# A change to a kernel

A Trainium2 kernel in raw Bass. Each change is traced through the code before it is run; then its result is given, and at the end why.

## The reference

~~~python
import jax, jax.numpy as jnp
from jax import lax
import numpy as np
D_MODEL = 1024
BATCH = 1
SEQ = 1024
DEPTH = 1
HG_HEADS = 8
HG_KEY = 128
HG_VAL = D_MODEL // HG_HEADS
HG_FDIM = HG_HEADS * HG_KEY
HG_VDIM = HG_HEADS * HG_VAL
HG_CHUNK = 64
ATT_GROUPS = ((128, 1), (512, 4), (2048, 16))
N_GROUPS = 3
ATT_HEADS = 8
ATT_HEAD_DIM = 64
ATT_DIM = ATT_HEADS * ATT_HEAD_DIM
ROPE_THETA = 10000.0
N_BRANCH = 2
NORM_EPS = 1e-6
IN_SIZES = (HG_FDIM, HG_FDIM, HG_VDIM, HG_VDIM, 3 * N_GROUPS * ATT_DIM, ATT_DIM, N_BRANCH * D_MODEL)
IN_COLS = HG_FDIM * 2 + HG_VDIM * 2 + 3 * N_GROUPS * ATT_DIM + ATT_DIM + N_BRANCH * D_MODEL
IN_SPLITS = (HG_FDIM, 2 * HG_FDIM, 2 * HG_FDIM + HG_VDIM, 2 * HG_FDIM + 2 * HG_VDIM,
             2 * HG_FDIM + 2 * HG_VDIM + 3 * N_GROUPS * ATT_DIM,
             2 * HG_FDIM + 2 * HG_VDIM + 3 * N_GROUPS * ATT_DIM + ATT_DIM)
kernel_name = "hybrid_hgrn2_dilated_attn_gated_merge"
def rmsnorm(x, w):
    xf = x.astype(jnp.float32)
    y = xf * lax.rsqrt(jnp.mean(xf * xf, axis=-1, keepdims=True) + NORM_EPS)
    return (y * w.astype(jnp.float32)).astype(x.dtype)
def rope_tables(positions, dim):
    inv_freq = ROPE_THETA ** (-jnp.arange(0, dim, 2, dtype=jnp.float32) / dim)
    ang = positions.astype(jnp.float32)[..., None] * inv_freq
    return jnp.cos(ang), jnp.sin(ang)
def apply_rope(t, cos, sin):
    c = cos[:, :, None, None, :]
    s = sin[:, :, None, None, :]
    t1, t2 = jnp.split(t, 2, axis=-1)
    return jnp.concatenate([t1 * c - t2 * s, t2 * c + t1 * s], axis=-1)
def hgrn2_chunked(q, k, logf, v):
    B, S, H, K = q.shape
    V = v.shape[-1]
    C = HG_CHUNK
    nC = S // C
    def chunks(t):
        return t.reshape(B, nC, C, H, t.shape[-1]).transpose(1, 0, 3, 2, 4)
    causal = jnp.tril(jnp.ones((C, C), dtype=bool))
    def step(state, xs):
        qc, kc, gc, vc = xs
        b = jnp.cumsum(gc, axis=2)
        diff = b[:, :, :, None, :] - b[:, :, None, :, :]
        decay = jnp.exp(jnp.where(causal[:, :, None], diff, -jnp.inf))
        scores = jnp.einsum('bhtk,bhtsk,bhsk->bhts', qc, decay, kc)
        o = (jnp.einsum('bhts,bhsv->bhtv', scores, vc)
             + jnp.einsum('bhtk,bhkv->bhtv', qc * jnp.exp(b), state))
        b_last = b[:, :, -1:, :]
        state = (jnp.exp(b_last)[:, :, 0, :, None] * state
                 + jnp.einsum('bhsk,bhsv->bhkv', kc * jnp.exp(b_last - b), vc))
        return state, o
    s0 = jnp.zeros((B, H, K, V), jnp.float32)
    _, o = lax.scan(step, s0, (chunks(q), chunks(k), chunks(logf), chunks(v)))
    return o.transpose(1, 0, 3, 2, 4).reshape(B, S, H, V)
def dilated_window_attention(q, k, v, window, dilation):
    B, S, H, E = q.shape
    n = window // dilation
    M = S // dilation
    nblk = -(-M // n)
    Mp = nblk * n
    def to_residue(t):
        t = t.reshape(B, M, dilation, H, E).transpose(0, 2, 3, 1, 4)
        return jnp.pad(t, ((0, 0), (0, 0), (0, 0), (0, Mp - M), (0, 0)))
    def key_blocks(t):
        t = jnp.pad(t, ((0, 0), (0, 0), (0, 0), (n, 0), (0, 0))).reshape(B, dilation, H, nblk + 1, n, E)
        return jnp.concatenate([t[:, :, :, :-1], t[:, :, :, 1:]], axis=-2)
    qb = to_residue(q).reshape(B, dilation, H, nblk, n, E)
    kb = key_blocks(to_residue(k))
    vb = key_blocks(to_residue(v))
    s = jnp.einsum('brhcqe,brhcke->brhcqk', qb, kb) * (E ** -0.5)
    i = jnp.arange(n)[:, None]
    j = jnp.arange(2 * n)[None, :]
    dist = i + n - j
    c = jnp.arange(nblk)[:, None, None]
    valid = (dist >= 0) & (dist <= n) & (c * n - n + j >= 0)
    s = jnp.where(valid, s, -jnp.inf)
    m = jnp.max(s, axis=-1)
    p = jnp.exp(s - m[..., None])
    l = jnp.sum(p, axis=-1)
    o = jnp.einsum('brhcqk,brhcke->brhcqe', p, vb)
    def back(t):
        rest = t.shape[5:]
        t = t.reshape(B, dilation, H, Mp, *rest)[:, :, :, :M]
        t = jnp.moveaxis(t, 3, 1)
        return t.reshape(B, S, H, *rest)
    return back(o), back(m), back(l)
def hybrid_layer(x, cos, sin, norm_w, w_in, lb, hgrn_norm_w, w_branch_a, w_branch_b, w_out):
    B, S, _ = x.shape
    h = rmsnorm(x, norm_w)
    z = h @ w_in
    hq, hf, hi, hg, aqkv, ag, gates = jnp.split(z, IN_SPLITS, axis=-1)
    f = lb + (1.0 - lb) * jax.nn.sigmoid(hf.astype(jnp.float32))
    shp = (B, S, HG_HEADS, HG_KEY)
    q_a = jax.nn.silu(hq.astype(jnp.float32)).reshape(shp)
    o_a = hgrn2_chunked(q_a, (1.0 - f).reshape(shp), jnp.log(f).reshape(shp),
                        hi.astype(jnp.float32).reshape(B, S, HG_HEADS, HG_VAL))
    o_a = rmsnorm(o_a, hgrn_norm_w) * jax.nn.silu(hg.astype(jnp.float32)).reshape(B, S, HG_HEADS, HG_VAL)
    y_a = o_a.reshape(B, S, HG_VDIM).astype(x.dtype) @ w_branch_a
    aqkv = aqkv.astype(jnp.float32).reshape(B, S, 3, N_GROUPS, ATT_HEADS, ATT_HEAD_DIM)
    q_b = apply_rope(aqkv[:, :, 0], cos, sin)
    k_b = apply_rope(aqkv[:, :, 1], cos, sin)
    v_b = aqkv[:, :, 2]
    outs, maxes, dens = [], [], []
    for g, (window, dilation) in enumerate(ATT_GROUPS):
        o_g, m_g, l_g = dilated_window_attention(q_b[:, :, g], k_b[:, :, g], v_b[:, :, g], window, dilation)
        outs.append(o_g)
        maxes.append(m_g)
        dens.append(l_g)
    ms = jnp.stack(maxes)
    wts = jnp.exp(ms - jnp.max(ms, axis=0))
    den = jnp.sum(wts * jnp.stack(dens), axis=0)
    num = jnp.sum(wts[..., None] * jnp.stack(outs), axis=0)
    o_b = (num / den[..., None]).reshape(B, S, ATT_DIM) * jax.nn.silu(ag.astype(jnp.float32))
    y_b = o_b.astype(x.dtype) @ w_branch_b
    g_a, g_b = jnp.split(jax.nn.sigmoid(gates), N_BRANCH, axis=-1)
    merged = g_a * y_a + g_b * y_b
    return x + merged @ w_out
def setup_inputs(seed: int = 0) -> dict:
    key = jax.random.key(seed)
    ks = jax.random.split(key, 12)
    x = jax.random.normal(ks[0], (BATCH, SEQ, D_MODEL), jnp.float32)
    offsets = jax.random.randint(ks[1], (BATCH, 1), 0, 4096, dtype=jnp.int32)
    positions = offsets + jnp.arange(SEQ, dtype=jnp.int32)[None, :]
    norm_w = 1.0 + 0.02 * jax.random.normal(ks[2], (DEPTH, D_MODEL), jnp.float32)
    w_in = jax.random.normal(ks[3], (DEPTH, D_MODEL, IN_COLS), jnp.float32) * D_MODEL ** -0.5
    lb_logits = 0.5 * jax.random.normal(ks[4], (DEPTH + 1, HG_FDIM), jnp.float32)
    hgrn_norm_w = 1.0 + 0.02 * jax.random.normal(ks[5], (DEPTH, HG_VAL), jnp.float32)
    w_branch_a = jax.random.normal(ks[6], (DEPTH, HG_VDIM, D_MODEL), jnp.float32) * HG_VDIM ** -0.5
    w_branch_b = jax.random.normal(ks[7], (DEPTH, ATT_DIM, D_MODEL), jnp.float32) * ATT_DIM ** -0.5
    w_out = jax.random.normal(ks[8], (DEPTH, D_MODEL, D_MODEL), jnp.float32) * D_MODEL ** -0.5
    final_norm_w = 1.0 + 0.02 * jax.random.normal(ks[9], (D_MODEL,), jnp.float32)
    return {"x": x, "positions": positions, "norm_w": norm_w, "w_in": w_in, "lb_logits": lb_logits,
            "hgrn_norm_w": hgrn_norm_w, "w_branch_a": w_branch_a, "w_branch_b": w_branch_b,
            "w_out": w_out, "final_norm_w": final_norm_w}
def reference(x, positions, norm_w, w_in, lb_logits, hgrn_norm_w, w_branch_a, w_branch_b, w_out, final_norm_w):
    cos, sin = rope_tables(positions, ATT_HEAD_DIM)
    lower_bounds = jnp.cumsum(jax.nn.softmax(lb_logits.astype(jnp.float32), axis=0), axis=0)
    for layer in range(DEPTH):
        x = hybrid_layer(x, cos, sin, norm_w[layer], w_in[layer], lower_bounds[layer], hgrn_norm_w[layer],
                         w_branch_a[layer], w_branch_b[layer], w_out[layer])
    return rmsnorm(x, final_norm_w)
_drawn_inputs = setup_inputs
def setup_inputs(seed=0):
    import zlib
    import numpy as np
    out = dict(_drawn_inputs(seed))
    spreads = {}
    factors = {'norm_w': 5.93, 'lb_logits': 3.166, 'hgrn_norm_w': 23.616, 'final_norm_w': 8.113}
    for name, (base, spread) in spreads.items():
        noise = np.random.default_rng([zlib.crc32(name.encode()), seed]).standard_normal(out[name].shape)
        drawn = base * np.exp(spread * noise) if base else spread * noise
        out[name] = __import__('jax').numpy.asarray(drawn.astype(out[name].dtype))
    for name, factor in factors.items():
        out[name] = (out[name] * factor).astype(out[name].dtype)
    return out
~~~

## The kernel

This version passes the check below. Parts that the changes do not touch are left out, as marked.

~~~python
import numpy as np
from contextlib import ExitStack
import concourse.bass as bass
from concourse import mybir
P = 128
D_MODEL = 1024
SEQ = 1024
KT = D_MODEL // P
HEADS = 8
NB = SEQ // P
HALF = SEQ // 2
GROUPS = 3
DILATIONS = (1, 4, 16)
PAIRS = 4
EDIM = 64
# ... lines 16 to 25 left out
NEG = -1e30
ROPE_THETA = 10000.0
TINY = 2.0 ** -64
def chunk_columns():
# ... lines 30 to 34 left out
    cols = []
# ... lines 36 to 45 left out
def shape_constants():
# ... lines 47 to 55 left out
    own = np.where(i >= s, 0.0, NEG)
    after = np.where(s >= i, 0.0, NEG)
    same = np.where((i >= s) & (i // 64 == s // 64), 0.0, NEG)
    mask = np.concatenate([own, after, own, same, same.T], 1).astype(np.float32)
# ... lines 60 to 68 left out
def build(nc, d, out):
# ... lines 70 to 74 left out
    with ctx:
        sem = lambda name: ctx.enter_context(nc.semaphore(name))
        top = [0]
        def place(name, shape, dt=f32):
            n = int(np.prod(shape[1:])) * {f32: 4, f32r: 4, i32: 4, bf16: 2, u8: 1}[dt]
            t = nc.alloc_sbuf_tensor_at(name, shape, dt, offset=top[0])
            top[0] += (n + 31) // 32 * 32
            assert top[0] <= nc.sbuf_usable_end // 32 * 32, (name, top[0])
            return t
        top[0] = (nc.sbuf_base + 31) // 32 * 32
        ident = place("ident", [P, P])
# ... lines 86 to 90 left out
        raw = place("raw", [P, 4, HALF])
# ... lines 92 to 96 left out
        mix_at = top[0]
        mix = place("mix", [P, 4, HALF])
        top[0] = mix_at
# ... lines 100 to 106 stand in the diff
        top[0] = phase_base
        x_in = place("x_in", [P, NB, D_MODEL])
        top[0] = phase_base + 84 * 1024
# ... lines 110 to 114 left out
        hs_hi, hs_lo = ([place(f"hs_{part}{n}", [P, KT // 2, HALF], f32r) for n in (1, 2, 4)] for part in ("hi", "lo"))
        top[0] = phase_base + 24 * 1024
        hs_sum = [place(f"hs_sum{n}", [P, KT // 2, HALF]) for n in (1, 2, 4)]
# ... lines 118 to 123 left out
        k_lv = [place(f"k_lv{s}", [P, HALF]) for s in range(2)]
        gate = [place("gate0", [P, SEQ])]
        hs3_at = top[0]
        hs3 = place("hs3", [P, KT // 2, HALF])
        top[0] = hs3_at
        gate.append(place("gate1", [P, SEQ]))
# ... lines 130 to 160 left out
        q_two, q_sh, k_two, k_sh = ([[None, None] for _ in range(GROUPS)] for _ in range(4))
        sides = {"q_two": q_two, "q_sh": q_sh, "k_two": k_two, "k_sh": k_sh}
        def place_side(name, g, h):
            sides[name][g][h] = place(f"{name}{g}{h}", [P, SEQ], f32r if g < 2 else f32)
        for name, g, h in (("q_two", 0, 0), ("q_two", 1, 0), ("q_two", 0, 1), ("q_sh", 0, 0), ("q_sh", 0, 1), ("q_two", 1, 1), ("q_sh", 1, 0),
                           ("q_sh", 1, 1), ("k_two", 0, 0), ("k_two", 0, 1), ("k_sh", 0, 0), ("k_sh", 0, 1), ("k_two", 1, 0), ("k_two", 1, 1),
                           ("k_sh", 1, 0)):
# ... lines 168 to 170 left out
        zz.append(place("zz1", [P, SEQ]))
# ... lines 172 to 174 left out
        pt_at = top[0]
        pt = [place(f"pt{s}", [P, HALF]) for s in range(2)]
        acc = [place(f"acc{h}", [P, SEQ]) for h in range(2)]
# ... lines 178 to 183 stand in the diff
        top[0] = pt_at
        r_den = place("r_den", [P, SEQ])
# ... lines 186 to 193 left out
        ob_hi = place("ob_hi", [P, PAIRS, SEQ], f32r)
        ob_lo = place("ob_lo", [P, PAIRS, SEQ], f32r)
# ... lines 196 to 209 left out
        pa, pb, pc = (ctx.enter_context(nc.psum_tensor(n, [P, 2, HALF], f32)) for n in ("pa", "pb", "pc"))
# ... lines 211 to 225 left out
        mask_done = sem("mask_done")
# ... lines 227 to 247 left out
        rows_in = [sem(f"rows_in{g}") for g in range(GROUPS)]
        ag_stored, ag_loaded = sem("ag_stored"), sem("ag_loaded")
# ... lines 250 to 256 stand in the diff
        br_hi_done, br_lo_done = sem("br_hi_done"), sem("br_lo_done")
        g_loaded = [sem(f"g_loaded{s}") for s in range(2)]
# ... lines 259 to 267 left out
        ACT_SQUARES, DVE_SQUARES = (0, 2, 6, 7), (1, 3, 4, 5)
        first = lambda i: isinstance(i, int) and i == 0
        def value(eng, v):
            return v if isinstance(v, int) else eng.to_reg(v)
        UNITS = [(g, h, m) for g in range(GROUPS) for h in range(2) for m in range(4 if g < 2 else 2)]
        N_UNITS = len(UNITS)
        UNIT_SLOTS = {1: (0,), 2: (1, 2, 3), 3: (4, 5), 4: (6, 7), 5: (8, 9), 6: (10, 11), 7: (12, 13), 8: (14, 15),
                      9: (16, 17), 10: (18, 19)}
        SUM_AFTER = [1, 3, 5, 7, 9, 11, 13, 15, 16, 17, 18, 19]
# ... lines 277 to 283 stand in the diff
        N_FACTOR = 1 + len(SPANS)
        SPAN_AT = (0, 0, 512, 768, 896, 960, 992, 1008)
        MAX_SLOTS = {8 + u: ((u // 4, u % 4),) for u in range(8)} | {16: ((2, 0), (2, 1))}
        N_MAX = 2 * GROUPS * NB
        max_count = lambda u: 2 * u if u <= 16 else 32 + 4 * (u - 16)
        def branch_tiles(n):
# ... lines 290 to 295 stand in the diff
            if g == 0:
                return [(c, 256 * (c - 2 * m), 2 if c < NB - 1 else 1) for c in (2 * m, 2 * m + 1)]
            if g == 1:
                return [(2 * m, 0, 2), (2 * m + 1, 256, 1)]
            return [(4 * m + c, P * c, 1) for c in range(4)]
# ... lines 301 to 312 left out
        early_half, late_half = slice(0, HALF), slice(HALF, SEQ)
# ... lines 314 to 326 left out
        def bank(p, role):
# ... lines 328 to 344 left out
        def _(sp):
            def load_w(n, s, src):
                sp.dma_start(w_stage[s][:, 0:src.shape[1], :], src).then_inc(w_loaded[s], 16)
# ... lines 348 to 383 left out
            def hgrn(i):
                for p in range(HG_PAIRS):
                    load_raw(pair(i, p), 0)
                    if p == 0 and not (isinstance(i, int) and i == 1):
                        made = value(sp, i - 1)
                        sp.wait_ge(const_in, 32)
                        sp.wait_ge(gb_in, made)
                        sp.dma_start(gate_d[1, bass.ds(i - 2, 1)].rearrange("a p t -> (a p) t"), gate[1][:]).then_inc(gate_stored[1], 16)
                    load_raw(pair(i, p), 1)
                    if p == 1:
                        made = value(sp, i)
                        sp.wait_ge(const_in, 32)
                        sp.wait_ge(ga_in, made)
                        sp.dma_start(gate_d[0, bass.ds(i, 1)].rearrange("a p t -> (a p) t"), gate[0][:]).then_inc(gate_stored[0], 16)
                    if p == 2:
                        made = value(sp, i)
                        sp.wait_ge(const_in, 32)
                        sp.wait_ge(oa_done, made)
# ... lines 402 to 410 left out
            sp.dma_start(pos_in[:].bitcast(i32), d["positions"].to_broadcast([P, SEQ])).then_inc(pos_loaded, 16)
# ... lines 412 to 415 left out
            def load_stage(n, s):
                if isinstance(n, int) and n >= N_IN:
# ... lines 418 to 422 left out
                    sp.dma_start(w_stage[s][:, 0:src.shape[1], :], src).then_inc(w_loaded[s], 16)
# ... lines 424 to 437 left out
            def attention(i, prev, cur):
                for c in range(AT_CHUNKS):
# ... lines 440 to 458 left out
                    if cur and c == 9:
                        if isinstance(i, int) and i == PAIRS - 1:
                            sp.wait_ge(rope_sum, 6 * PAIRS)
# ... lines 462 to 474 left out
                        if prev:
                            kept = value(sp, 16 * i)
                            sp.wait_ge(const_in, 32)
                            sp.wait_ge(ob_stored, kept)
                        sp.dma_start(m_rows[:], m_d[bass.ds(i, 1)].rearrange("a (h g b) q -> (a h) g (b q)", h=2, g=GROUPS)).then_inc(m_loaded, 16)
                        rows_to_queries(i)
                    if cur and 1 <= c <= 6:
# ... lines 482 to 487 left out
                        elif prev:
                            kept = value(sp, 16 * i)
                            sp.wait_ge(const_in, 32)
                            sp.wait_ge(ag_stored, kept)
# ... lines 492 to 511 left out
            for t in range(2, N_BR - 1):
                if t >= 4:
                    sp.wait_ge(br_lo_done, t - 3)
                if t == 2:
                    sp.wait_ge(avt_made, 3 * PAIRS)
                if t == 3:
                    sp.wait_ge(m_stored, 16 * PAIRS)
# ... lines 519 to 550 left out
            sp.dma_start(fnw[:], d["final_norm_w"].to_broadcast([P, D_MODEL])).then_inc(fnw_loaded, 16)
# ... lines 552 to 555 left out
            sp.dma_start(out[P * (NB - 1):, HALF:], yy[:, NB - 1, HALF:]).then_inc(out_stored, 16)
            sp.wait_ge(out_act, 1)
            sp.dma_start(out[P * (NB - 1):, 0:HALF], yy[:, NB - 1, 0:HALF]).then_inc(out_stored, 16)
            sp.wait_ge(out_stored, 16 * NB + 16)
        @block.gpsimd
        def _(pool):
# ... lines 562 to 564 left out
            pool.wait_ge(xt_made, 2 * KT)
            for m in range(6):
                src = level_in[:, P * m:P * (m + 1)].rearrange("p (a c) -> p a c", a=1).to_broadcast([P, 4, P])
# ... lines 568 to 574 stand in the diff
            def pad(part, what):
                pads[0] += 1
                nc.gpsimd.memset(part, what).then_inc(padded, 1)
# ... lines 578 to 582 left out
            def pad_group(g):
                for h in range(2):
                    other, row = slice(EDIM * (1 - h), EDIM * (2 - h)), slice(EDIM * (1 - h), EDIM * (1 - h) + 1)
                    as_f32 = lambda ap: ap.bitcast(f32) if g < 2 else ap
                    if g < 2:
                        pad(as_f32(q_sh[g][h][other, :]), 0.0)
                    pad(as_f32(k_sh[g][h][other, :]), 0.0)
                    pad(as_f32(k_sh[g][h][row, :]), 1.0)
            pool.wait_ge(oa_done, HEADS)
            pad_group(0)
            pool.wait_ge(oa_stored, 16 * HEADS)
# ... lines 594 to 604 stand in the diff
                k, hf = u % KT, u // KT
                if u >= 4:
                    pe.wait_ge(h_lo_done, u - 3)
                for t in range(4):
                    last = nc.tensor.transpose((pa, pb)[u // 2 % 2][:, u % 2, P * t:P * (t + 1)],
                                               x_in[:, 4 * hf + t, P * k:P * (k + 1)], ident[:])
                last.then_inc(xt_made, 1)
            def keep_running(times):
                wide = inv128[:].rearrange("p (a c) -> p a c", a=1).to_broadcast([P, 4, P])
                for _ in range(times):
# ... lines 615 to 619 left out
            for t in range(4):
# ... lines 621 to 623 left out
                for k in range(4):
                    last = nc.tensor.transpose((pa, pb)[k // 2][:, k % 2, P * t:P * (t + 1)], x_in[:, t, P * k:P * (k + 1)], ident[:])
# ... lines 626 to 671 left out
            def product(i, p, u):
# ... lines 673 to 693 left out
                opens = u in (0, 1, 3)
# ... lines 695 to 827 left out
            def maxima_of_both(i, m):
# ... lines 829 to 834 left out
                for blk, at, _ in max_queries(2, m):
                    cols = slice(P * blk, P * blk + P)
                    for h in range(2):
                        rows = slice(EDIM * h, EDIM * (h + 1))
                        last = nc.tensor.matmul(max_bank(i, 2, m)[:, h, at:at + P], q_hi2[h][rows, cols], k_hi2[rows, cols], start=True, stop=True)
                        if blk == 4 * m + 3:
                            last.then_inc(mx_made, 1)
            def scores_t(i, u):
                g, h, m = UNITS[u]
                base = (i - 1) * N_UNITS
# ... lines 845 to 849 left out
                if u >= 2:
                    pe.wait_ge(pt_done, base + u - 1)
                pe.wait_ge(qk_lo_done, i * 4)
                pe.wait_ge(q_dupped, i * 4)
                pe.wait_ge(k_copied, i * 4)
                pe.wait_ge(padded, PADS)
# ... lines 856 to 875 stand in the diff
                        bank = (blk + q) // 4
                        opens = (blk + q) % 4 == 0 and q == (1 if g == 0 and blk else 0)
                        closes = (blk + q) % 4 == 3 and q == 0
                        if opens:
                            k = (2 * g + h) * 2 + bank
# ... lines 881 to 887 stand in the diff
                    c = slot // 2
                    if first(i):
                        for part_of in range(2):
                            project(N_HG + c, c % 2, slot % 2, range(4 * part_of, 4 * part_of + 4))
                            hgrn_tail(HEADS, slot, part_of == 0)
# ... lines 893 to 896 left out
                            pe.wait_ge(ms_ln, 2 * HEADS)
                        if slot == 9:
                            pe.wait_ge(on_done, HEADS)
# ... lines 900 to 908 stand in the diff
                            if 3 <= slot < 7:
                                branch(0, 0, hf, (slot - 3,))
                            elif slot == 12:
# ... lines 912 to 914 left out
                    if cur:
                        for g, m in MAX_SLOTS.get(slot, ()):
# ... lines 917 to 921 left out
                    if cur and slot == 17:
                        maxed, summed = value(pe, i * N_MAX + N_MAX), value(pe, i * N_SUMS)
# ... lines 924 to 927 left out
                        nc.tensor.transpose(pc[0:2 * GROUPS * NB, 0, 0:P], m_all[:], ident[:]).then_inc(mt_made, 1)
# ... lines 929 to 955 left out
            pe.wait_ge(mask_done, MASKS)
# ... lines 957 to 993 left out
            pe.wait_ge(ob_taken, N_SUMS * PAIRS)
# ... lines 995 to 1005 left out
        def _(act):
            act.wait_ge(lb_step, 3)
            nc.scalar.activation(lb[:, 1:3, :], lb[:, 1:3, :], ACT.Exp).then_inc(lb_step, 1)
# ... lines 1009 to 1036 left out
            def take(n, hf, dst, func, **kw):
                act.wait_ge(z_made[hf], n + 1)
                src = pc[:, hf, :] if isinstance(n, int) and n == 1 else z_ps[hf][:]
                nc.scalar.activation(dst[:, HALF * hf:HALF * (hf + 1)], src, func, **kw).then_inc(z_taken[hf], 1)
# ... lines 1041 to 1141 left out
            def round_sums(n, half):
                act.wait_ge(hs_step, HS_STEPS)
                ks = slice(2 * half, 2 * half + 2)
                if n < 3:
                    nc.scalar.activation(hs_hi[n][:, ks, :], hs_sum[n][:, ks, :], ACT.Copy).then_inc(hs_hi_done, 1)
                else:
                    act.wait_ge(h_saved, 32)
                    act.wait_ge(z_made[1], N_HG)
                    nc.scalar.activation(h_hi[:, ks, late_half], hs3[:, ks, :], ACT.Copy).then_inc(hs_hi_done, 1)
# ... lines 1151 to 1157 left out
            def norm_ln(i, hf):
                act.wait_ge(ms_made, i * 2 - 1 + hf)
                nc.scalar.activation(o_rs[:, HALF * hf:HALF * (hf + 1)], ms_bank(i, hf), ACT.Ln, bias=col[:, 2:3]).then_inc(ms_ln, 1)
            def norm_exp(i):
                act.wait_ge(ms_ln, i * 2)
                nc.scalar.activation(o_rs[:], o_rs[:], ACT.Exp, scale=-0.5).then_inc(ors_done, 1)
# ... lines 1164 to 1182 left out
            for slot in range(2 * HG_CHUNKS):
# ... lines 1184 to 1187 left out
                if slot == 6:
                    act.wait_ge(mask_done, MASKS)
# ... lines 1190 to 1242 left out
                        next_f(i)
            hgrn(1)
            with act.Fori(2, HEADS) as i:
                hgrn(i)
            def unit_exps(i, slot):
# ... lines 1248 to 1256 stand in the diff
                    n = N_HG + i * AT_CHUNKS + c
                    if cur and hf == 0:
# ... lines 1259 to 1276 left out
                    if cur and 4 <= slot <= 10 and hf == 0:
                        j = (slot - 4) // 2
                        act.wait_ge(rope_sum, i * 6 + j + 1)
                        if prev:
                            act.wait_ge(st_made, (i - 1) * N_UNITS + (8, 16)[j // 2])
                        for h in range(2):
                            rows = slice(EDIM * h, EDIM * (h + 1))
                            nc.scalar.activation((q_two, k_two)[j % 2][j // 2][h][rows, :], zz[j % 2][rows, :], ACT.Copy).then_inc(qk_hi_done, 1)
                    if cur and slot == 14:
                        act.wait_ge(rope_sum, i * 6 + 5)
                        for h in range(2):
                            rows = slice(EDIM * h, EDIM * (h + 1))
                            nc.scalar.activation(q_hi2[h][rows, :], q_sh[2][h][rows, :], ACT.Copy).then_inc(q2_rounded, 1)
                    if cur and slot in (15, 17, 19):
                        g = (slot - 15) // 2
                        act.wait_ge(avt_made, i * 3 + g + 1)
                        for b in range(2):
                            dst = vb[:, g, 4 * b:4 * b + 4, :].rearrange("p c (x e) -> p c x e", e=EDIM)[:, :, 0:3:2, :]
                            nc.scalar.activation(dst, pb[:, b, :].rearrange("p (c x e) -> p c x e", c=4, x=2), ACT.Copy).then_inc(av_taken, 1)
                    if cur:
                        if c < 6:
# ... lines 1298 to 1309 left out
                            if slot in (4, 8):
                                j = (slot - 4) // 2
                                act.wait_ge(qk_hi_done, i * 8 + 2 * j + 2)
                                for h in range(2):
                                    own, other = slice(EDIM * h, EDIM * (h + 1)), slice(EDIM * (1 - h), EDIM * (2 - h))
                                    nc.scalar.activation(q_two[j // 2][h][other, :], q_two[j // 2][h][own, :].bitcast(f32), ACT.Copy).then_inc(q_dupped, 1)
                            if slot in (6, 10):
                                j = (slot - 4) // 2
                                act.wait_ge(qk_hi_done, i * 8 + 2 * j + 2)
                                for h in range(2):
                                    rows = slice(EDIM * h, EDIM * (h + 1))
                                    nc.scalar.activation(k_sh[j // 2][h][rows, :], k_two[j // 2][h][rows, :].bitcast(f32), ACT.Copy).then_inc(k_copied, 1)
# ... lines 1322 to 1347 left out
                    if prev and slot == (14 if cur else 13):
# ... lines 1349 to 1352 left out
                        nc.scalar.activation(r_den[:], r_den[:], ACT.Exp, scale=-1.0).then_inc(den_done, 1)
# ... lines 1354 to 1365 left out
            def branch_hi(t):
                if t == 0:
                    act.wait_ge(z_made[1], N_IN)
                if t == HEADS:
                    act.wait_ge(st_made, (PAIRS - 1) * N_UNITS + 16)
                if t == N_BR - 1:
                    act.wait_ge(ob_done, 2 * PAIRS)
# ... lines 1373 to 1432 left out
            nc.scalar.activation(yy[:, t, 0:HALF], yy[:, t, 0:HALF], ACT.Copy, scale=o_stat[:, 2, t:t + 1]).then_inc(out_act, 1)
        @block.vector
        def _(dve):
# ... lines 1436 to 1440 left out
            def lower_bound():
                dve.wait_ge(lb_step, 4)
                nc.vector.tensor_tensor(lb[:, 3, :], lb[:, 1, :], lb[:, 2, :], ALU.add).then_inc(lb_step, 1)
# ... lines 1444 to 1448 left out
                nc.vector.tensor_scalar(lb[:, 5, :], lb[:, 4, :], -1.0, 1.0, ALU.mult, ALU.add).then_inc(lb_step, 1)
# ... lines 1450 to 1457 left out
            def square(t):
# ... lines 1459 to 1462 left out
                nc.vector.tensor_tensor_reduce(out=ff[:], in0=x_in[:, t, :], in1=x_in[:, t, :], scale=1.0, scalar=0.0,
                                               op0=ALU.mult, op1=ALU.add, accum_out=x_ss[:, t:t + 1]).then_inc(ss_dve, 1)
# ... lines 1465 to 1470 left out
            def early_sum(k):
                dve.wait_ge(h_lo_done, k + 1)
                nc.vector.tensor_tensor(hs_sum[1 + k // 4][:, k % 4, :], h_hi[:, k, early_half].bitcast(f32), h_lo[:, k, early_half].bitcast(f32), ALU.add).then_inc(early_done, 1)
# ... lines 1474 to 1492 left out
            def keys(i):
# ... lines 1494 to 1499 left out
                nc.vector.tensor_scalar(ff[:], ff[:], lb[:, 5, head], lb[:, 4, head], ALU.mult, ALU.add).then_inc(f_done, 1)
# ... lines 1501 to 1504 left out
                nc.vector.tensor_scalar(second_of_pairs(kk[:]), second_of_pairs(ff[:])[:, :, ::-1], -1.0, 1.0, ALU.mult, ALU.add).then_inc(k_done, 1)
# ... lines 1506 to 1532 left out
            def add_bank(i, p, u):
# ... lines 1534 to 1537 left out
                if u == 1 and p == 1:
                    dve.wait_ge(vt_made, 2 * i)
                    nc.vector.tensor_tensor(first_of_pairs(vt[:, early_half]), first_of_pairs(src), first_of_pairs(other[:]), ALU.add)
                    nc.vector.tensor_tensor(second_of_pairs(vt[:, early_half])[:, :, ::-1], second_of_pairs(src), second_of_pairs(other[:]), ALU.add).then_inc(sum_taken, 1)
# ... lines 1542 to 1549 left out
                nc.vector.tensor_tensor(dst[:, late_half if u == 4 else early_half], src, other[:], ALU.add).then_inc(sum_taken, 1)
            def sum_tokens(k):
# ... lines 1552 to 1558 left out
                for to, kt in ((late, k), (late_next, k + KT // 2)):
                    nc.vector.tensor_tensor(to, h_hi[:, kt, late_half].bitcast(f32), h_lo[:, kt, late_half].bitcast(f32), ALU.add).then_inc(hs_step, 1)
# ... lines 1561 to 1563 left out
                nc.vector.tensor_tensor(s1, late, late_next, ALU.add).then_inc(hs_step, 1)
# ... lines 1565 to 1568 left out
            def sums_lo(n, half):
                dve.wait_ge(hs_hi_done, 2 * n + half + 1)
                ks = slice(2 * half, 2 * half + 2)
                if n < 3:
                    nc.vector.tensor_tensor(hs_lo[n][:, ks, :], hs_sum[n][:, ks, :], hs_hi[n][:, ks, :].bitcast(f32), ALU.subtract).then_inc(hs_lo_done, 1)
                else:
                    nc.vector.tensor_tensor(h_lo[:, ks, late_half], hs3[:, ks, :], h_hi[:, ks, late_half].bitcast(f32), ALU.subtract).then_inc(hs_lo_done, 1)
# ... lines 1576 to 1586 left out
            def wider_factors(i, m):
# ... lines 1588 to 1600 left out
                nc.vector.tensor_tensor(late, late, each[:, :, 0, :].to_broadcast([P, HALF // span, span]), ALU.mult).then_inc(lv_done, 1)
            def pick(i, j):
                made, taken = value(dve, i * N_UNIT_HG + j + 1), value(dve, i * N_UNIT_HG + j)
                span = SPANS[j - 2] if j >= 2 else 1
                dve.wait_ge(mask_done, MASKS)
                dve.wait_ge(lvl_made, made)
# ... lines 1607 to 1620 left out
                mask = level_mask[:, j, :].rearrange("p (n l) -> p n l", l=span)
                nc.vector.copy_predicated(dst, mask, src).then_inc(lvl_taken, 1)
# ... lines 1623 to 1625 left out
            def hgrn_tail(i, slot):
                if slot == 0:
                    widen(i - 1, 6)
                if slot == 1:
# ... lines 1630 to 1632 left out
                    for c in range(1, NB):
# ... lines 1634 to 1636 left out
                        else:
                            dve.wait_ge(s_done, (i - 1) * 7 + c - 1)
                            nc.vector.scalar_tensor_tensor(state[:, c, :], state[:, c - 1, :], spans_f(7)[:, c - 1:c], src, ALU.mult, ALU.add).then_inc(s_done, 1)
# ... lines 1640 to 1724 left out
            def row_max(i, g, m, h):
                u = 2 * (g * 4 + m) + h
                todo = max_queries(g, m)
                for k, (blk, at, before) in enumerate(todo):
                    lo, w = (at, 2 * P) if before else (at if g == 2 else at + P, P)
                    mask = mask_b[:, 4 * P:] if g == 2 else mask_b[:, 2 * P - w:2 * P]
                    peaks = max_bank(i, g, m)[:, h, lo:lo + w]
                    at_m = (h * GROUPS + g) * NB + blk
                    done = max_count(u) + k
                    made, written = value(dve, i * 20 + u + 1), value(dve, i * N_MAX + done - 1)
                    dve.wait_ge(mask_done, MASKS)
                    if k == 0:
                        dve.wait_ge(mx_made, made)
                    if not first(i) or done >= 2:
                        dve.wait_ge(mx_taken, written)
                    nc.vector.tensor_tensor_reduce(out=peaks, in0=peaks, in1=mask, scale=1.0, scalar=NEG,
                                                       op0=ALU.add, op1=ALU.max, accum_out=m_all[:, at_m:at_m + 1]).then_inc(mx_taken, 1)
            two_pi = 2 * np.pi
            parts = [6.28125, float(np.float32(np.floor((two_pi - 6.28125) * 2 ** 20) / 2 ** 20))]
            parts.append(float(np.float32(two_pi - parts[0] - parts[1])))
            magic = 1.5 * 2 ** 23
            lim = float(np.nextafter(np.float32(np.pi), np.float32(0)))
            steps = [0]
            def link(ins):
                steps[0] += 1
                ins.then_inc(rope_step, 1)
                dve.wait_ge(rope_step, steps[0])
            def turn_count(s):
                link(nc.vector.tensor_scalar(turns[:], cos_t[:], 1.0 / two_pi, 0.25 * s, ALU.mult, ALU.add))
                link(nc.vector.tensor_scalar(turns[:], turns[:], magic, magic, ALU.add, ALU.subtract))
            def less_turns(dst, parts_of_turn, src):
                for part_of_turn in parts_of_turn:
                    link(nc.vector.scalar_tensor_tensor(dst[:], turns[:], -part_of_turn, src[:], ALU.mult, ALU.add))
                    src = dst
            def rope_angles(slot):
# ... lines 1760 to 1771 left out
                else:
                    less_turns(cos_t, parts[2:], cos_t)
                    link(nc.vector.tensor_scalar(cos_t[:], cos_t[:], float(np.pi / 2), None, ALU.add))
                    link(nc.vector.tensor_scalar(cos_t[:], cos_t[:], lim, -lim, ALU.min, ALU.max))
                    assert steps[0] == ROPE_STEPS
            def attention(i, prev, cur):
                for slot in range(2 * AT_CHUNKS):
                    c, hf = slot // 2, slot % 2
                    n = N_HG + i * AT_CHUNKS + c
                    if prev:
                        for k in SUM_SLOTS.get(slot, ()):
                            g, h, b = k // 4, k // 2 % 2, k % 2
                            dve.wait_ge(pu_made, (i - 1) * N_UNITS + SUM_AFTER[k] + 1)
                            if k == 0:
                                for rows in rows_in[1:]:
                                    dve.wait_ge(rows, i * 32)
                            if g == 0:
                                nc.vector.tensor_copy(acc[h][:, HALF * b:HALF * (b + 1)], pc[:, b, :]).then_inc(ob_taken, 1)
                            else:
# ... lines 1791 to 1793 left out
                                nc.vector.tensor_tensor(dst, pc[:, b, :].rearrange("p (r i) -> p r i", r=r // 2), dst, ALU.add).then_inc(ob_taken, 1)
                    if cur:
                        for g, m in MAX_SLOTS.get(slot - 1, ()):
                            for h in range(2):
                                row_max(i, g, m, h)
                    if cur and slot in (12, 14):
# ... lines 1800 to 1802 left out
                        if prev:
                            dve.wait_ge(st_made, i * N_UNITS)
                        for h in range(2):
                            rows = slice(EDIM * h, EDIM * (h + 1))
                            dst = (q_sh, k_sh)[j % 2][2][h]
# ... lines 1808 to 1810 left out
                        else:
                            last.then_inc(k2_summed, 1)
                            dve.wait_ge(k2_summed, i + 1)
                            nc.vector.tensor_tensor(k_hi2[:], zz[1][:], z_swap[:], ALU.add).then_inc(rope_sum, 1)
# ... lines 1815 to 1835 left out
                    if cur and 3 <= slot <= 13 and hf == 1:
# ... lines 1837 to 1847 left out
                        if j < 4:
                            nc.vector.tensor_tensor(zz[j % 2][:], zz[j % 2][:], z_swap[:], ALU.add).then_inc(rope_sum, 1)
                    if cur and 4 <= slot <= 10 and hf == 0:
                        j = (slot - 4) // 2
                        g = j // 2
                        for h in range(2):
# ... lines 1854 to 1856 left out
                            own, other = slice(EDIM * h, EDIM * (h + 1)), slice(EDIM * (1 - h), EDIM * (2 - h))
# ... lines 1858 to 1884 left out
            def branch_w_lo(n):
                kt, s = HEADS if n % 2 == 0 else PAIRS, n % 2
                dve.wait_ge(w_hi_done, w_seq(n))
                ks = branch_tiles(n)
                nc.vector.tensor_tensor(w_lo[s][:, ks, :], w_stage[s][:, 0:kt, :], w_hi[s][:, ks, :].bitcast(f32), ALU.subtract).then_inc(w_lo_done, 1)
# ... lines 1890 to 1908 left out
            def split_out_lo(n):
# ... lines 1910 to 1912 left out
                cols = slice(P * c, P * c + P)
                nc.vector.tensor_tensor(lo[:, :, cols], out_stage(c), hi[:, :, cols].bitcast(f32), ALU.subtract).then_inc(w_lo_done, 1)
            for j in range(KT):
# ... lines 1916 to 1926 left out
                for hf in range(2):
                    t = slice(HALF * hf, HALF * (hf + 1))
                    dve.wait_ge(z_taken[hf], N_IN + 2 * j + 2)
                    nc.vector.tensor_tensor(part[:, t], part[:, t], g_in[1][:, t], ALU.add).then_inc(mg_sum, 1)
# ... lines 1931 to 1934 left out
            for t in range(NB):
                dve.wait_ge(qa_made, t + 1)
                dve.wait_ge(y_loaded[t], 16)
                nc.vector.tensor_tensor(yy[:, t, 0:2 * P], (z_ps[t % 4][:, 0:2 * P] if t % 4 < 2 else pb[:, t % 2, 0:2 * P]), yy[:, t, 0:2 * P], ALU.add).then_inc(qa_taken, 1)
# ... lines 1939 to 1941 left out
            def add_x(t, part_of):
                src = (pc, pa, pb)[t % 3]
                dve.wait_ge(pb_made, 2 * t + part_of + 1)
                if part_of == 0:
                    nc.vector.tensor_tensor(yy[:, t, 2 * P:6 * P], src[:, 0, :], yy[:, t, 2 * P:6 * P], ALU.add).then_inc(pb_taken, 1)
                else:
                    nc.vector.tensor_tensor(yy[:, t, 6 * P:], src[:, 1, 0:2 * P], yy[:, t, 6 * P:], ALU.add).then_inc(pb_taken, 1)
# ... lines 1949 to 1964 left out
            nc.vector.tensor_scalar(o_stat[:, 3, 1:2], o_stat[:, 0, t:t + 1], 1.0 / D_MODEL, EPS, ALU.mult, ALU.add).then_inc(last_mean, 1)
# ... lines 1966 to 1971 left out
            nc.vector.tensor_scalar(yy[:, t, HALF:], yy[:, t, HALF:], o_stat[:, 2, t:t + 1], None, ALU.mult).then_inc(out_done, 1)
# ... lines 1973 to 1996 left out
~~~

## The check

Each version is built for the chip and then run in the instruction-level simulator with its race detector on. The run must end, and the outputs must be finite and agree with the reference within bounds. A version can fail by a data race, a semaphore race, a deadlock, NaN or inf, wrong values, a read of memory that it has not written, or a refusal by the build. The simulator fills memory that was never written with NaN and refuses most reads of bytes that still belong to an earlier tile.

## Change 1, to the kernel above

~~~diff
--- before.py
+++ after.py
@@ -100,7 +100,6 @@
         cos_t = place("cos_t", [P, SEQ])
         sin_t = place("sin_t", [P, SEQ])
         mask_b = place("mask_b", [P, 5 * P], bf16)
-        ident_b = place("ident_b", [P, P], bf16)
         h_hi = place("h_hi", [P, KT, SEQ], f32r)
         h_lo = place("h_lo", [P, KT, SEQ], f32r)
         phase_base = top[0]
@@ -178,6 +177,7 @@
         for name, g, h in (("k_sh", 1, 1), ("q_sh", 2, 0), ("q_sh", 2, 1), ("k_sh", 2, 0), ("k_sh", 2, 1)):
             place_side(name, g, h)
         part_at = top[0] - 4 * SEQ
+        pt.append(place("pt2", [P, HALF]))
         top[0] = part_at - 3 * 4 * SEQ
         q_hi2 = [None, place("q_hi21", [P, SEQ], f32r)]
         q_hi2[0] = place("q_hi20", [P, SEQ], f32r)
@@ -250,7 +250,8 @@
         avt_made, av_taken = sem("avt_made"), sem("av_taken")
         mx_made, mx_taken, mt_made, mt_taken = sem("mx_made"), sem("mx_taken"), sem("mt_made"), sem("mt_taken")
         m_stored, m_loaded, mj_done, shift_done = sem("m_stored"), sem("m_loaded"), sem("mj_done"), sem("shift_done")
-        st_made, pt_done, pu_made = sem("st_made"), sem("pt_done"), sem("pu_made")
+        st_made, pt_done, cut_done, pu_made = sem("st_made"), sem("pt_done"), sem("cut_done"), sem("pu_made")
+        cut_step = sem("cut_step")
         ob_taken = sem("ob_taken")
         den_ln, den_done, den_ag, ob_done, ob_stored = sem("den_ln"), sem("den_done"), sem("den_ag"), sem("ob_done"), sem("ob_stored")
         br_loaded = [sem(f"br_loaded{s}") for s in range(4)]
@@ -277,7 +278,7 @@
         SUM_SLOTS = {3: (0,), 4: (1,), 5: (2,), 6: (3,), 7: (4,), 8: (5,), 9: (6,), 10: (7, 8), 11: (9, 10), 12: (11,)}
         N_SUMS = len(SUM_AFTER)
         ROPE_STEPS = 16
-        MASKS = 9
+        MASKS = 8
         PADS = 17
         N_BR = HEADS + PAIRS
         N_UNIT_HG = 2 + len(SPANS)
@@ -290,6 +291,8 @@
             return slice(0, HEADS) if n % 2 == 0 else slice(PAIRS * (n // 2 % 2), PAIRS * (n // 2 % 2 + 1))
         def out_stage(c):
             return out_stages[c if c < 6 else c - 6][:]
+        def cut_steps(i, u):
+            return 4 * i + u - 15
         def max_bank(i, g, m):
             return pc if (g, m) == (2, 1) or (first(i) and m % 2) else pa
         def unit_keys(g, m):
@@ -568,7 +571,6 @@
                 nc.gpsimd.tensor_copy(level_mask[:, m, :].rearrange("p (a c) -> p a c", c=P), src).then_inc(mask_done, 1)
             nc.gpsimd.memset(scores[:], 0.0).then_inc(mask_done, 1)
             nc.gpsimd.tensor_copy(mask_b[:], mask_in[:, 0:5, :].rearrange("p a b -> p (a b)")).then_inc(mask_done, 1)
-            nc.gpsimd.tensor_copy(ident_b[:], ident[:]).then_inc(mask_done, 1)
             pool.wait_ge(pv_made, HEADS)
             pool.wait_ge(lvl_made, N_UNIT_HG * HEADS)
             pads = [0]
@@ -594,11 +596,32 @@
             pad_group(1)
             pad_group(2)
             assert pads[0] == PADS
+            zero = pool.to_reg(0.0)
+            def keep_window(i, u):
+                g, h, m = UNITS[u]
+                cols = sum(P * n for _, _, n in unit_keys(g, m))
+                pool.wait_ge(pt_done, i * N_UNITS + u + 1)
+                whole = pt[u % 3][:, 0:cols].rearrange("p (b c) -> p b c", c=P)
+                own = whole if g == 2 else whole[:, 0::2, :]
+                kept = nc.gpsimd.affine_select(own, own, [[0, own.shape[1]], [1, P]], ALU.is_ge, zero, base=0, channel_multiplier=-1)
+                if g == 2:
+                    kept.then_inc(cut_step, 1)
+                    pool.wait_ge(cut_step, cut_steps(i, u))
+                    last = nc.gpsimd.memset(whole[0:P // 2, :, P // 2:], 0.0)
+                else:
+                    after = whole[:, 1::2, :]
+                    last = nc.gpsimd.affine_select(after, after, [[0, after.shape[1]], [-1, P]], ALU.is_ge, zero, base=0, channel_multiplier=1)
+                last.then_inc(cut_done, 1)
             for i in range(PAIRS):
+                if i:
+                    for u in range(N_UNITS):
+                        keep_window(i - 1, u)
                 pool.wait_ge(mx_made, i * 20 + 20)
                 nc.gpsimd.memset(q_sh[2][0][EDIM:, :], 0.0).then_inc(q2_cleared, 1)
                 pool.wait_ge(q2_cleared, 2 * i + 1)
                 nc.gpsimd.memset(q_sh[2][1][0:EDIM, :], 0.0).then_inc(q2_cleared, 1)
+            for u in range(N_UNITS):
+                keep_window(PAIRS - 1, u)
         @block.tensor
         def _(pe):
             def x_transpose(u):
@@ -856,20 +879,16 @@
                 pe.wait_ge(rope_sum, i * 6)
                 units = unit_keys(g, m)
                 cols = sum(P * n for _, _, n in units)
-                bank = pb[:, u % 2, 0:cols]
-                twice = lambda ap, n: ap.rearrange("p (a c) -> p a c", a=1).to_broadcast([P, n, ap.shape[1]])
-                mask = twice(mask_b[:, 3 * P:4 * P], 4) if g == 2 else mask_b[:, 0:cols] if cols == 3 * P else twice(mask_b[:, 0:2 * P], 2)
-                nc.tensor.matmul(bank, ident_b[:], mask, start=True, stop=False)
                 for blk, at, n in units:
                     dst = pb[:, u % 2, at:at + P * n]
                     ks, qs = slice(P * blk, P * blk + P), slice(P * blk, P * (blk + n))
                     if g < 2:
-                        nc.tensor.matmul(dst, k_two[g][h][:, ks], q_two[g][h][:, qs], start=False, stop=False)
-                    last = nc.tensor.matmul(dst, k_sh[g][h][:, ks], q_sh[g][h][:, qs], start=False, stop=blk == units[-1][0])
+                        nc.tensor.matmul(dst, k_two[g][h][:, ks], q_two[g][h][:, qs], start=True, stop=False)
+                    last = nc.tensor.matmul(dst, k_sh[g][h][:, ks], q_sh[g][h][:, qs], start=g == 2, stop=True)
                 last.then_inc(st_made, 1)
             def weighted(i, u):
                 g, h, m = UNITS[u]
-                pe.wait_ge(pt_done, (i - 1) * N_UNITS + u + 1)
+                pe.wait_ge(cut_done, (i - 1) * N_UNITS + u + 1)
                 made = (i - 1) * N_SUMS
                 for blk, at, n in unit_keys(g, m):
                     for q in range(n):
@@ -881,7 +900,7 @@
                             if k >= 2:
                                 pe.wait_ge(ob_taken, made + k - 1)
                         last = nc.tensor.matmul(pc[:, bank, P * ((blk + q) % 4):P * ((blk + q) % 4 + 1)], vb[:, g, blk, EDIM * h:EDIM * h + P],
-                                                pt[u % 2][:, at + P * q:at + P * q + P], start=opens, stop=closes)
+                                                pt[u % 3][:, at + P * q:at + P * q + P], start=opens, stop=closes)
                 last.then_inc(pu_made, 1)
             def attention(i, prev, cur):
                 for slot in range(2 * AT_CHUNKS):
@@ -900,9 +919,10 @@
                     if prev:
                         for u in UNIT_SLOTS.get(slot, ()):
                             scores_t(i, u)
-                            if u:
-                                weighted(i, u - 1)
+                            if u >= 2:
+                                weighted(i, u - 2)
                         if slot == 11:
+                            weighted(i, N_UNITS - 2)
                             weighted(i, N_UNITS - 1)
                     if not cur:
                         for hf in range(2):
@@ -1248,9 +1268,9 @@
                 for u in UNIT_SLOTS.get(slot, ()):
                     act.wait_ge(st_made, (i - 1) * N_UNITS + u + 1)
                     cols = sum(P * k for _, _, k in unit_keys(UNITS[u][0], UNITS[u][2]))
-                    if u >= 2:
-                        act.wait_ge(pu_made, (i - 1) * N_UNITS + u - 1)
-                    nc.scalar.activation(pt[u % 2][:, 0:cols], pb[:, u % 2, 0:cols], ACT.Exp).then_inc(pt_done, 1)
+                    if u >= 3:
+                        act.wait_ge(pu_made, (i - 1) * N_UNITS + u - 2)
+                    nc.scalar.activation(pt[u % 3][:, 0:cols], pb[:, u % 2, 0:cols], ACT.Exp).then_inc(pt_done, 1)
             def attention(i, prev, cur):
                 for slot in range(2 * AT_CHUNKS):
                     c, hf = slot // 2, slot % 2
~~~

### Trace

1. Hunks in order.
 - `ident_b` (256 bytes per partition) is dropped; `phase_base` falls by 256.
 - `pt2`, `[P, HALF]` f32, 2048 bytes, is placed after `k_sh21`.
 - Semaphores `cut_done` and `cut_step` are added.
 - `MASKS` goes from 9 to 8.
 - `cut_steps(i, u)` is added.
 - The `ident_b` copy on Pool goes.
 - Pool gains `keep_window`: `affine_select` and `memset` on `pt`.
 - `scores_t` loses the mask matmul into `pb` and gets new start/stop flags.
 - `weighted` waits on `cut_done`, reads `pt[u % 3]` and runs two units late.
 - `unit_exps` writes `pt[u % 3]` and waits on `pu_made` three units back.

2. `MASKS`. The increments of `mask_done` on Pool are six level copies (`for m in range(6)`), the `scores` memset and the `mask_b` copy, which makes 8. The new constant matches, and `mask_b` itself is still read by `row_max`. The printed uses of `ident_b` are both removed.

3. `pt2` space. After `k_sh21` the top is T; `part_at = T - 4096`, taken before the append, so it is unchanged relative to the other sides. `pt2` covers T to T+2048. `q_hi21` starts at T-16384 and `q_hi20` at T-12288, so both end at T-8192, clear of `pt2`. The total cannot be formed, since lines 86 to 90 and 130 to 160 are left out; `place` asserts the limit. Tiles of other phases that may cover T are also in left-out lines.

4. Unit numbering. `UNITS` has 8 for g=0 (0 to 7), 8 for g=1 (8 to 15) and 4 for g=2 (16 to 19), so `N_UNITS` is 20. `cut_step` increments only for g=2, four per pair. `cut_steps(0,16)` = 1, `cut_steps(0,19)` = 4, `cut_steps(1,16)` = 5, `cut_steps(3,19)` = 16. Each equals the running count exactly.

5. Could the pipeline deadlock? PE issues scores 0, 1, 2, weighted 0, scores 3, weighted 1, and so on to scores 19, weighted 17, then 18 and 19 at slot 11.
 - Exp 3 waits `pu_made` >= 1 (weighted 0), issued before scores 3.
 - Weighted 0 waits `cut_done` >= 1, which needs `pt_done` >= 1, exp 0.
 - Scores 10 waits `pt_done` >= base+9 (exps 0 to 8); exp 8 needs `pu_made` >= 6 (weighted 5), issued after scores 7.
 - Exp 19 needs `pu_made` >= 17 (weighted 16), issued after scores 18.
 Every wait points backward, so no cycle appears.

6. Pool's order against the maxima. In trip i>=1 Pool cuts all of pair i-1, then waits `mx_made` for pair i. The cuts finish around slot 11, and they need only exps of the previous pair. The last maxima come at slot 16. `q2_cleared` for pair i-1 was given in the prior trip, before these cuts. The trailing loop cuts pair 3 in the pass without `cur`. No cycle is found.

7. Reuse of `pt` across pairs. Slot 2 is last read by weighted 17 and next written by exp 2 of the next pair, which has no `pu_made` wait. That exp waits `st_made` of scores issued later on PE; the Trainium skill's TensorE page says matmuls start and complete in program order, so weighted 17 has finished. Slots 0 and 1 were last used by units 18 and 19, whose weighted matmuls likewise precede those scores. `r_den` lies over slots 0 and 1 only, as before.

8. Pool completion. For g<2 two `affine_select` instructions touch disjoint column blocks, and only the second increments `cut_done`. The GPSIMD page warns that consecutive Pool instructions are no barrier between cores. Yet each core runs its own share in order and the increment needs all eight cores done, so the second's completion covers the first's. For g=2 the select and the memset overlap in bytes, and `cut_step` orders them. Pool touches `pt` in SBUF, never PSUM.

9. Are the masks equivalent? Own blocks keep c - p >= 0, which is query >= key, matching `own`. After blocks keep p - c >= 0, matching `after`. For g=0, m=0 the blocks are own, after, own, after; for m=3 and for g=1 they are own, after, own. The slices `0::2` and `1::2` fit both. For g=2, causality plus zero at p<64, c>=64 equals `same`. The selected support is right.

10. PSUM flags. For g<2 each key block opens with `start=True` on `k_two` and closes with `k_sh`. The second block's start clears bits over the whole bank but not data, and the first block's group has already closed. For g=2 the single matmul both starts and stops. `pb` bank u%2 is free because `pt_done` >= base+u-1 covers unit u-2. Values are complete.

11. What does Exp read now? Before, -1e30 was in the bank before the exponential, so excluded pairs gave exactly 0. Now `nc.scalar.activation(pt[u % 3][:, 0:cols], pb[:, u % 2, 0:cols], ACT.Exp)` acts on the raw shifted score of excluded pairs too. Is the shift an upper bound for those? The shift row comes from `m_all`, filled by `row_max` with `mask_b` added, so the maximum covers allowed keys only. An excluded score can exceed it without limit.

12. By how much? `norm_w` is scaled by 5.93, so h has standard deviation near 5.93, and so has z (w_in has variance 1/1024). A score sums 64 products and is scaled by 1/8: its standard deviation is 5.93² × 8 / 8, about 35. Exp overflows fp32 above about 88.7, or 2.5 deviations.

13. First token. Query 0 may see only itself in each group, so its joint maximum is the largest of three self scores, near 0.85 deviations or +30. Group 0's own block holds 127 excluded keys for it, whose largest score is near 2.6 deviations, about 91. The gap averages about 61 with a spread of roughly 33, so one head and group passes 88.7 perhaps one time in five. With 8 heads and 3 groups that is 24 trials for token 0 alone. Tokens 1 to 15 also have few keys (only themselves in group 2, and tokens 1 to 3 only themselves in group 1). At least one +inf in `pt` is close to certain.

14. Does the inf reach the output? `affine_select` replaces rather than multiplies, and the memset overwrites, so PE would see 0. If only final outputs counted, values would be right. The check's failures include inf on the way, and the ACT instruction itself writes inf to `pt` in the first units of pair 0, before Pool removes it.

15. Weighing. Order, counts, slots and masks close. The one fault is an exponential of unmasked scores under a maximum taken over allowed keys, which overflows for early tokens with these scaled inputs. The forecast is inf on the way; the remaining doubt is whether an inf later overwritten counts.

Verdict before the run: it produces NaN or inf (chance of passing: 24 in 100).

### Result

The version produced NaN or inf.

~~~text
NonfiniteError: dt.float32@pb_set:[[1024, 128], [1, 512]]_acted has 2 nonfinite elements, 0.0030517578125%
~~~

## Trying a fix

Step 11 found it. `pb_set:[[1024, 128], [1, 512]]_acted` names the `ACT.Exp` over 512 columns of `pb`; its 2 nonfinite elements are 0.0030517578125% of 65536. The mask must act before the exponential, so the selects should fill raw scores with `NEG`, then `Exp` follows.

~~~diff
--- before.py
+++ after.py
@@ -252,5 +252,5 @@
         m_stored, m_loaded, mj_done, shift_done = sem("m_stored"), sem("m_loaded"), sem("mj_done"), sem("shift_done")
         st_made, pt_done, cut_done, pu_made = sem("st_made"), sem("pt_done"), sem("cut_done"), sem("pu_made")
-        cut_step = sem("cut_step")
+        cut_step, exp_done = sem("cut_step"), sem("exp_done")
         ob_taken = sem("ob_taken")
         den_ln, den_done, den_ag, ob_done, ob_stored = sem("den_ln"), sem("den_done"), sem("den_ag"), sem("ob_done"), sem("ob_stored")
@@ -597,5 +597,5 @@
             pad_group(2)
             assert pads[0] == PADS
-            zero = pool.to_reg(0.0)
+            shut = pool.to_reg(NEG)
             def keep_window(i, u):
                 g, h, m = UNITS[u]
@@ -604,12 +604,12 @@
                 whole = pt[u % 3][:, 0:cols].rearrange("p (b c) -> p b c", c=P)
                 own = whole if g == 2 else whole[:, 0::2, :]
-                kept = nc.gpsimd.affine_select(own, own, [[0, own.shape[1]], [1, P]], ALU.is_ge, zero, base=0, channel_multiplier=-1)
+                kept = nc.gpsimd.affine_select(own, own, [[0, own.shape[1]], [1, P]], ALU.is_ge, shut, base=0, channel_multiplier=-1)
                 if g == 2:
                     kept.then_inc(cut_step, 1)
                     pool.wait_ge(cut_step, cut_steps(i, u))
-                    last = nc.gpsimd.memset(whole[0:P // 2, :, P // 2:], 0.0)
+                    last = nc.gpsimd.memset(whole[0:P // 2, :, P // 2:], NEG)
                 else:
                     after = whole[:, 1::2, :]
-                    last = nc.gpsimd.affine_select(after, after, [[0, after.shape[1]], [-1, P]], ALU.is_ge, zero, base=0, channel_multiplier=1)
+                    last = nc.gpsimd.affine_select(after, after, [[0, after.shape[1]], [-1, P]], ALU.is_ge, shut, base=0, channel_multiplier=1)
                 last.then_inc(cut_done, 1)
             for i in range(PAIRS):
@@ -889,5 +889,5 @@
             def weighted(i, u):
                 g, h, m = UNITS[u]
-                pe.wait_ge(cut_done, (i - 1) * N_UNITS + u + 1)
+                pe.wait_ge(exp_done, (i - 1) * N_UNITS + u + 1)
                 made = (i - 1) * N_SUMS
                 for blk, at, n in unit_keys(g, m):
@@ -1271,5 +1271,9 @@
                     if u >= 3:
                         act.wait_ge(pu_made, (i - 1) * N_UNITS + u - 2)
-                    nc.scalar.activation(pt[u % 3][:, 0:cols], pb[:, u % 2, 0:cols], ACT.Exp).then_inc(pt_done, 1)
+                    nc.scalar.activation(pt[u % 3][:, 0:cols], pb[:, u % 2, 0:cols], ACT.Copy).then_inc(pt_done, 1)
+                for u in UNIT_SLOTS.get(slot, ()):
+                    act.wait_ge(cut_done, (i - 1) * N_UNITS + u + 1)
+                    cols = sum(P * k for _, _, k in unit_keys(UNITS[u][0], UNITS[u][2]))
+                    nc.scalar.activation(pt[u % 3][:, 0:cols], pt[u % 3][:, 0:cols], ACT.Exp).then_inc(exp_done, 1)
             def attention(i, prev, cur):
                 for slot in range(2 * AT_CHUNKS):
~~~

`Exp` now meets only allowed scores or `NEG`, which gives 0. `pt_done` still frees `pb`, and `exp_done` feeds `weighted`. A copy of unit u needs weighted u-3, whose exponential belongs to an earlier slot, so no cycle is seen. Remaining risks are a register holding the float `NEG`, one more semaphore, and ordering faults that the inf hid. They leave a pass likely. Chance of passing: 77 in 100.

The patched version passed the check.

The pass confirms the reordering: `affine_select` and `memset` put `NEG` into raw scores before `Exp` reads them, with no race or deadlock found in the simulator; the version was not run on a chip. The message names no function, only an activation over 512 columns of `pb`; that it was this `Exp` follows from the code and the pass. This cures the fault and keeps the masking on Pool. It adds one ACT instruction per unit, the copy out of `pb`, and `Exp` now waits for Pool. "The mask must act before the exponential" is too strong: capping the scores first and zeroing afterwards would also serve.

## Why change 1 failed

The message shows the deciding rule: a nonfinite activation result fails the run, even if Pool would overwrite it before PE reads it. What protected `Exp` before was the mask matmul into `pb`, which opened the bank's group with -1e30 on the excluded pairs. On a chip (not run) `keep_window` is written to replace every excluded element before PE reads it, so outputs may be right.

The trace in hindsight. The forecast was right, by the real cause: steps 11 to 13 decided it. A slip: in step 3 `q_hi21` ends at T-12288 and only `q_hi20` at T-8192, which leaves `pt2` clear all the same. Step 14's "in the first units of pair 0" was a guess: the message gives a 512-column unit but neither pair nor unit. Step 9 assumed which axis `i` and `s` index, and step 11 followed the shift row partly through left-out lines. The first run settles the doubt of step 15: an inf that is overwritten later counts. The patched version keeps the selects' patterns, the start/stop flags, `pt2` and Pool's order, so its pass supports steps 3, 6, 8, 9 and 10. It changes the waits of ACT and PE around the exponential, so steps 5 and 7 stay closed only on paper for the version as traced.

To carry over. When a mask moves from before an exponential to after it, check whether a masked-out score can exceed the subtracted maximum by more than the exponential can hold (about 88.7 in fp32) at the test's input scale; zeroing afterwards does not stop the overflow that the simulator reports.
